# A change to a kernel

A Trainium2 kernel in raw Bass. Each change is traced through the code before it is run; then its result is given, and at the end why.

## The inputs

From the reference program:

~~~python
D_MODEL = 4096
BATCH = 1
SEQ = 256
DEPTH = 1
HEAD_DIM = 128
N_HEADS_A = D_MODEL // (2 * HEAD_DIM)
N_KV_A = N_HEADS_A // 4
GROUP_A = N_HEADS_A // N_KV_A
N_HEADS_B = D_MODEL // (2 * HEAD_DIM)
CMP_LEN = 32
CMP_STRIDE = 16
CMP_HIDDEN = 256
SEL_LEN = 64
TOP_N = 16
WIN = 512
DILATIONS = ((128, 1), (512, 4), (2048, 16))
BLK = 128
SEL_CHUNK = 32
ROPE_THETA = 10000.0
EPS = 1e-6
FORCE_BONUS = 1e4
NEG = -1e30
C_IN = (2 * N_HEADS_A * HEAD_DIM + 3 * N_HEADS_A + 6 * N_KV_A * HEAD_DIM
        + 4 * N_HEADS_B * HEAD_DIM)
kernel_name = "hymba_nsa_dilated_hybrid_block"
_drawn_inputs = setup_inputs
def setup_inputs(seed: int = 0) -> dict:
    key = jax.random.key(seed)
    ks = jax.random.split(key, 14)
    f32 = jnp.float32
    x = jax.random.normal(ks[0], (BATCH, SEQ, D_MODEL), f32)
    offset = jax.random.randint(ks[1], (BATCH, 1), 0, 1024, dtype=jnp.int32)
    positions = (offset + jnp.arange(SEQ, dtype=jnp.int32)[None, :]).astype(jnp.int32)
    pre_norm_w = 1.0 + 0.05 * jax.random.normal(ks[2], (DEPTH, D_MODEL), f32)
    post_norm_w = 1.0 + 0.05 * jax.random.normal(ks[3], (DEPTH, D_MODEL), f32)
    w_in = jax.random.normal(ks[4], (DEPTH, D_MODEL, C_IN), f32) * D_MODEL ** -0.5
    b_gate = 0.01 * jax.random.normal(ks[5], (DEPTH, 3 * N_HEADS_A), f32)
    cmp_pe_k = 0.1 * jax.random.normal(ks[6], (DEPTH, CMP_LEN, HEAD_DIM), f32)
    cmp_pe_v = 0.1 * jax.random.normal(ks[7], (DEPTH, CMP_LEN, HEAD_DIM), f32)
    cmp_wk1 = jax.random.normal(ks[8], (DEPTH, CMP_LEN * HEAD_DIM, CMP_HIDDEN), f32) * (CMP_LEN * HEAD_DIM) ** -0.5
    cmp_wk2 = jax.random.normal(ks[9], (DEPTH, CMP_HIDDEN, HEAD_DIM), f32) * CMP_HIDDEN ** -0.5
    cmp_wv1 = jax.random.normal(ks[10], (DEPTH, CMP_LEN * HEAD_DIM, CMP_HIDDEN), f32) * (CMP_LEN * HEAD_DIM) ** -0.5
    cmp_wv2 = jax.random.normal(ks[11], (DEPTH, CMP_HIDDEN, HEAD_DIM), f32) * CMP_HIDDEN ** -0.5
    mix_width = (N_HEADS_A + N_HEADS_B) * HEAD_DIM
    w_out = jax.random.normal(ks[12], (DEPTH, mix_width, D_MODEL), f32) * mix_width ** -0.5
    return {"x": x, "positions": positions, "pre_norm_w": pre_norm_w, "post_norm_w": post_norm_w,
            "w_in": w_in, "b_gate": b_gate, "cmp_pe_k": cmp_pe_k, "cmp_pe_v": cmp_pe_v,
            "cmp_wk1": cmp_wk1, "cmp_wk2": cmp_wk2, "cmp_wv1": cmp_wv1, "cmp_wv2": cmp_wv2,
            "w_out": w_out}
def setup_inputs(seed=0):
    import zlib
    import numpy as np
    out = dict(_drawn_inputs(seed))
    spreads = {}
    factors = {'b_gate': 25.285, 'cmp_pe_k': 4.866}
    for name, (base, spread) in spreads.items():
        noise = np.random.default_rng([zlib.crc32(name.encode()), seed]).standard_normal(out[name].shape)
        drawn = base * np.exp(spread * noise) if base else spread * noise
        out[name] = __import__('jax').numpy.asarray(drawn.astype(out[name].dtype))
    for name, factor in factors.items():
        out[name] = (out[name] * factor).astype(out[name].dtype)
    return out
~~~

## The kernel

This version passes the check below. Parts that the changes do not touch are left out, as marked.

~~~python
import math
from contextlib import ExitStack
import concourse.bass as bass
import numpy as np
from concourse import mybir
from concourse.alu_op_type import AluOpType as ALU
F32 = mybir.dt.float32
F32R = mybir.dt.float32r
I32 = mybir.dt.int32
ACT = mybir.ActivationFunctionType
AX = mybir.AxisListType
P = 128
D_MODEL, SEQ, HEAD = 4096, 256, 128
TILES = SEQ // P
KB = D_MODEL // P
PAIRS = KB // 2
NC = 512
GROUPS = 4
HPG = 4
N_HEADS = 16
N_GATE = 3 * N_HEADS
CMP_LEN, CMP_STRIDE, CMP_HIDDEN = 32, 16, 256
N_CMP = SEQ // CMP_STRIDE - 1
CMP_PAD = 16
ROW_STEP = 32
SCALE = HEAD ** -0.5
EPS = 1e-6
NEG = -1e30
ROPE_THETA = 10000.0
RAW_SLOTS, SPLIT_SLOTS, LEAD = 4, 4, 3
# ... lines 31 to 35 left out
C_KC, C_VC, C_VW = 2, 3, 4
C_KW, C_CMP, C_QA0 = 5, 6, 7
STARTERS = 2
C_A = 8
C_B = C_A + 2 * GROUPS - 1
C_OUT = C_B + 4 * GROUPS
N_OUT = D_MODEL // NC
FILL_KSL, FILL_HIDDEN, FILL_GATE, FILL_KW, FILL_KC, FILL_VC, FILL_A = 4, 6, 7, (8, 10), 9, 11, 12
FILLS_A, FILLS_FINAL = 11, 2
FILL_B = FILL_A + GROUPS * (FILLS_A + FILLS_FINAL) - FILLS_FINAL
FILLS_B = FILLS_FINAL + 2 + 2 + 3
FILL_LAST = FILL_B + GROUPS * FILLS_B
UNITS_A, UNITS_B = 7, 3
UNIT_B = GROUPS * UNITS_A
UNITS = [(0, 0, 4), (1, 0, 2), (1, 2, 2)]
# ... lines 51 to 60 left out
def build(nc, x, x_t, positions, norm_cols, consts, w_in, w1, w2, post_w, w_out, out):
    ctx = ExitStack()
    with ctx:
        at = [1152]
        def sb(name, shape, dt=F32, offset=None):
            size = 4 * math.prod(shape[1:])
            where = at[0] if offset is None else offset
            if offset is None:
                at[0] += (size + 31) // 32 * 32
            t = nc.alloc_sbuf_tensor_at(name, shape, dt, offset=where)
            return t, where
        x_parts, _ = sb("x_parts", [P, KB, 2, SEQ], F32R)
        x_hi, x_lo = x_parts[:, :, 0, :], x_parts[:, :, 1, :]
        mix_t, region = sb("mix_t", [P, KB, SEQ])
        xt_raw, _ = sb("xt_raw", [P, KB, SEQ], offset=region)
        flat, _ = sb("flat", [P, CMP_LEN, 2, 2, GROUPS * CMP_PAD], F32R, offset=region)
        y, _ = sb("y", [P, TILES, D_MODEL], offset=region)
        raw, _ = sb("raw", [P, RAW_SLOTS, 2, NC])
# ... lines 79 to 88 stand in the diff
        probs_t, pt_off = sb("probs_t", [P, 2, NC])
        mixed, _ = sb("mixed", [P, TILES, NC])
        held_14, _ = sb("held_14", [P, 2, 2, NC], F32R, offset=pt_off)
        wpost, _ = sb("wpost", [P, 2, NC])
        gate_w, _ = sb("gate_w", [P, KB, 2 * N_GATE], F32R, offset=pt_off)
        tok_a, tok_off = sb("tok_a", [P, TILES, NC])
        tok_b, _ = sb("tok_b", [P, TILES, NC])
        held_15, _ = sb("held_15", [P, 2, 2, NC], F32R, offset=tok_off)
        held = {PAIRS - 2: held_14, PAIRS - 1: held_15}
        rot, _ = sb("rot", [P, TILES, NC])
        rot_tmp, _ = sb("rot_tmp", [P, NC])
        cst, _ = sb("cst", [P, CONST_COLS])
        pos_i, _ = sb("pos_i", [P, TILES], I32)
        pos_f, _ = sb("pos_f", [P, TILES])
        trig, _ = sb("trig", [P, 2, TILES, 64])
        turns, vc_off = sb("turns", [P, 2, TILES, 64])
        w2_sb, _ = sb("w2_sb", [P, 2, 2, P])
        halves, _ = sb("halves", [P, 2, CMP_HIDDEN])
        fold, _ = sb("fold", [P, 64])
# ... lines 108 to 115 stand in the diff
        probs_c = rows_c[:, :, :, 0:CMP_PAD]
        negmax, _ = sb("negmax", [P, 4, HPG])
        den, _ = sb("den", [P, 4, HPG])
        rden, _ = sb("rden", [P, 4, HPG])
        weight, _ = sb("weight", [P, 4, HPG])
        cstat, _ = sb("cstat", [P, 4, TILES, HPG])
        stat, _ = sb("stat", [P, 8, TILES])
        scl, _ = sb("scl", [P, 2, TILES])
        ssq, _ = sb("ssq", [P, 2, TILES])
        ssum, _ = sb("ssum", [P, TILES])
        junk, _ = sb("junk", [P, NC])
        gate_sum = junk[0:2 * N_GATE, 0:SEQ]
        assert at[0] <= nc.sbuf_usable_end, at[0]
        norm_w, _ = sb("norm_w", [P, KB])
# ... lines 130 to 137 left out
        ident = const(P)
        causal, dilated = const(384), const(384)
# ... lines 140 to 149 left out
        trans = psum("trans", [P, NC])
        heads = psum("heads", [P, TILES, NC])
        sum_banks = [heads[:, 0, :], heads[:, 1, :], scores[:, :]]
        diag = rot[:, 0, 0:P]
        def sem(name):
            return ctx.enter_context(nc.semaphore(name))
# ... lines 156 to 171 left out
        weights_used = sem("weights_used")
# ... lines 173 to 177 left out
        acc1_free = sem("acc1_free")
        tr_done = sem("tr_done")
        tr_free = sem("tr_free")
        scores_done = sem("scores_done")
        scores_free = sem("scores_free")
        max_ready = sem("max_ready")
# ... lines 184 to 186 left out
        probs_ready = sem("probs_ready")
        heads_done = sem("heads_done")
# ... lines 189 to 193 left out
        mix_ready = sem("mix_ready")
# ... lines 195 to 207 left out
        bias_ready = sem("bias_ready")
        flat_zeroed = sem("flat_zeroed")
        flat_step = sem("flat_step")
# ... lines 211 to 217 stand in the diff
        gelu_ready = sem("gelu_ready")
        tanh_done = sem("tanh_done")
        y_square = sem("y_square")
# ... lines 221 to 241 left out
        def _(sp):
            def load_pair(src, c, n, col, width=NC):
                first = sp.snap(col) if not isinstance(col, int) else col
# ... lines 245 to 258 left out
            for n in range(PAIRS):
                for j, first in enumerate((KSL, VSL)):
                    p = starter(n, j)
                    slot = p % RAW_SLOTS
# ... lines 263 to 302 left out
            def load_residual(col):
                first = sp.snap(col) if not isinstance(col, int) else col
# ... lines 305 to 307 left out
            def load_post(j, c, col):
                first = sp.snap(col)
# ... lines 310 to 329 left out
        def _(pool):
# ... lines 331 to 341 left out
            def rope(src, t, chunk, tile_no):
                pool.wait_ge(acc0_free if t == 0 else acc1_free, chunk + 1)
# ... lines 344 to 348 left out
                nc.gpsimd.tensor_tensor(r4, s4, cos, ALU.mult).then_inc(rope_muls, 1)
                nc.gpsimd.tensor_tensor(m4[:, :, 0, :], s4[:, :, 1, :], sin, ALU.mult).then_inc(rope_muls, 1)
                nc.gpsimd.tensor_tensor(m4[:, :, 1, :], s4[:, :, 0, :], sin, ALU.mult).then_inc(rope_muls, 1)
# ... lines 352 to 359 left out
            for t in range(TILES):
                rope(tok_b, t, C_KSL, t)
            nc.gpsimd.memset(rows_c[:, :, :, :], 0.0).then_inc(rows_zeroed, 1)
            pool.wait_ge(flat_step, 2 * 6)
            nc.gpsimd.memset(gelu_rows[:, :, :, :], 0.0).then_inc(rows_zeroed, 1)
# ... lines 365 to 371 stand in the diff
                for t in range(TILES):
                    rope(tok_a, t, C_A + 1 + 2 * g, 6 + t + 2 * g)
            with pool.Fori(0, GROUPS) as g:
# ... lines 375 to 378 left out
        def _(pe):
            def gemm_pair(c, n, parity, width=NC, hi=x_hi, lo=x_lo, tiles=range(TILES), ready=None, wait_banks=True,
                          at=None, late=None):
                if n == 0 and wait_banks:
                    pe.wait_ge(acc0_free, c - 1)
                    pe.wait_ge(acc1_free, c - 1)
# ... lines 385 to 391 left out
                for kk in range(2):
# ... lines 393 to 396 left out
                    for t in tiles:
                        o = acc[:, parity, t, 0:width]
                        stat_hi, stat_lo = hi[:, k, t * P:(t + 1) * P], lo[:, k, t * P:(t + 1) * P]
                        mov_hi = w_hi[:, s, kk, 0:width] if late is None else late[:, 0, kk, :]
                        mov_lo = w_lo[:, s, kk, 0:width] if late is None else late[:, 1, kk, :]
# ... lines 402 to 409 left out
                if tiles != (0,):
                    last.then_inc(weights_used, 1)
                elif n == PAIRS - 1:
                    last.then_inc(last_tile0, 1)
            def transpose4(src, fill):
                if fill is not None:
                    pe.wait_ge(tr_free, fill)
                for b in range(4):
                    last = nc.tensor.transpose(trans[:, b * P:(b + 1) * P], src[:, b * P:(b + 1) * P], ident)
                last.then_inc(tr_done, 1)
# ... lines 420 to 422 left out
            def unit_scores(u, unit, q_t, keys, fills):
                t, h0, nh = UNITS[u]
                pe.wait_ge(tr_free, fills)
                pe.wait_ge(scores_free, unit)
                nk = P * (t + 1)
                for i in range(nh):
                    last = nc.tensor.matmul(scores[:, i * nk:(i + 1) * nk], q_t[:, h0 + i, t * P:(t + 1) * P],
                                            keys(h0 + i, nk), start=True, stop=True)
                last.then_inc(scores_done, 1)
# ... lines 432 to 438 stand in the diff
                    for b in range(t + 1):
# ... lines 440 to 447 stand in the diff
                    t = n - 1
                    pe.wait_ge(acc0_free if t == 0 else acc1_free, c)
                    transpose4(tok_a[:, t, :], fill + t)
                if n == 3:
                    pe.wait_ge(tr_free, fill + 2)
# ... lines 453 to 460 left out
                if n == 6:
                    pe.wait_ge(probs_ready, unit + 1)
                    pe.wait_ge(tr_free, fill + 4)
                    for t in range(TILES):
                        last = nc.tensor.transpose(trans[:, t * P:(t + 1) * P],
                                                   rows_c[:, t, :, :].rearrange("p h c -> p (h c)"), ident)
# ... lines 467 to 490 stand in the diff
                    unit_scores(u, unit + u, qrot_t, lambda h, nk: k_t[:, 0, h, 0:nk], fill)
# ... lines 492 to 501 stand in the diff
                if n in (6, 10):
                    t = (n - 6) // 4
                    pe.wait_ge(mix_ready, tiles_mixed + t + 1)
# ... lines 505 to 522 left out
            for c, parity in ((C_VC, 0), (C_VW, 1)):
                for n in range(PAIRS):
                    if n in (1, 2):
                        fill = 2 * (c - C_VC) + n - 1
                        pe.wait_ge(acc0_free if n == 1 else acc1_free, c)
# ... lines 528 to 531 left out
            for n in range(PAIRS):
# ... lines 533 to 540 left out
                if n == 0:
                    pe.wait_ge(acc0_free, C_CMP - 1)
                    pe.wait_ge(acc1_free, C_CMP - 1)
# ... lines 544 to 552 left out
            for n in range(PAIRS):
                if n == 2:
                    pe.wait_ge(halves_ready, 1)
                    pe.wait_ge(acc0_free, C_CMP + 1)
                    pe.wait_ge(acc1_free, C_CMP + 1)
                    pe.wait_ge(tr_free, FILL_HIDDEN)
# ... lines 559 to 563 left out
                    last.then_inc(tr_done, 1)
                if n == 3:
                    pe.wait_ge(gate_moved, 2)
                    pe.wait_ge(tr_free, FILL_GATE)
# ... lines 568 to 573 left out
                    last.then_inc(tr_done, 1)
# ... lines 575 to 577 left out
                if n == 7:
                    pe.wait_ge(gelu_ready, 1)
                    pe.wait_ge(w2_landed, 16)
                    pe.wait_ge(tr_free, FILL_KC)
# ... lines 582 to 584 left out
                    last.then_inc(tr_done, 1)
                if n == 9:
                    pe.wait_ge(rows_ready, 1)
                    pe.wait_ge(tr_free, FILL_VC)
# ... lines 589 to 592 left out
                    last.then_inc(tr_done, 1)
                gemm_pair(C_QA0, n, 0)
            def attention_a_chunk(c, g, fill, unit, tiles_rotated):
                for n in range(PAIRS):
                    attention_a(n, c, g, fill, unit, tiles_rotated)
                    gemm_pair(c, n, 1)
            for g in range(GROUPS - 1):
# ... lines 600 to 611 stand in the diff
                    for n in range(PAIRS):
                        if n in (4, 5):
                            rotated(n - 4, 12 + 2 * j + n - 4 + 4 * g, FILL_B + 2 + 2 * j + n - 4 + FILLS_B * g)
                        gemm_pair(C_B + 1 + j + 4 * g, n, (j + 1) % 2)
# ... lines 616 to 638 left out
        def _(act):
# ... lines 640 to 644 left out
            def split(c, n, width=NC):
                act.wait_ge(raw_landed[n % RAW_SLOTS], 16 * (PAIRS // RAW_SLOTS * c + n // RAW_SLOTS + 1))
                if lag(16 * c + n - SPLIT_SLOTS + 1):
                    act.wait_ge(weights_used, 16 * c + (n - SPLIT_SLOTS + 1))
                nc.scalar.activation(w_hi[:, n % SPLIT_SLOTS, :, 0:width], raw[:, n % RAW_SLOTS, :, 0:width],
                                     ACT.Copy).then_inc(hi_ready, 1)
            def evacuate(c, parity, dst, scale):
                act.wait_ge(weights_used, PAIRS * (c + 1))
                nc.scalar.activation(dst, acc[:, parity, 0, :], ACT.Copy, scale=scale).then_inc(acc0_free, 1)
            def take_fill(fill, dst, src=None, scale=1.0):
                act.wait_ge(tr_done, fill + 1)
                src = trans[:, :].rearrange("p (h t) -> p h t", h=HPG) if src is None else src
                nc.scalar.activation(dst, src, ACT.Copy, scale=scale).then_inc(tr_free, 1)
            def exp_unit(u, slot, unit):
                t, h0, nh = UNITS[u]
# ... lines 660 to 668 stand in the diff
                nc.scalar.activation(mixed[:, t, :], tok_b[:, t, :], ACT.Exp, scale=-1.0).then_inc(ez_ready, 1)
            r0, rq0 = scl[:, 0, 0:1], scl[:, 1, 0:1]
            def square_pair(n):
# ... lines 672 to 691 left out
            for p in range(STARTERS * PAIRS + LEAD):
                n = p // STARTERS
                if p == STARTERS * PAIRS + LEAD - 1:
                    act.wait_ge(stats_ready, 1)
                    act.wait_ge(weights_used, STARTERS * PAIRS - 1)
                    nc.scalar.activation(tok_b[:, 0, :], acc[:, 1, 0, :], ACT.Copy, scale=r0).then_inc(acc0_free, 1)
# ... lines 698 to 718 left out
            for n in range(LEAD, PAIRS + LEAD):
                split(C_VW, n)
                if n == LEAD + 1:
                    act.wait_ge(gate_landed, 16)
                    nc.scalar.activation(gate_w[:, :, 0:N_GATE], gate_raw[:, :, :], ACT.Copy).then_inc(gatew_step, 1)
            evacuate(C_VW, 1, v_tok[:, 1, 0, :], r0)
            for p in range(LEAD, 2 * PAIRS + LEAD):
# ... lines 726 to 728 left out
                if p == 2 * PAIRS + LEAD - 1:
                    act.wait_ge(weights_used, 16 * C_KW + beside(PAIRS - 1, 0) + 1)
                    nc.scalar.activation(tok_a[:, 0, :], acc[:, 0, 0, :], ACT.Copy, scale=r0).then_inc(acc0_free, 1)
                split(C_KW, p)
            for n in range(LEAD, PAIRS + LEAD):
                at = n - LEAD
                if at == 4:
                    act.wait_ge(gelu_step, 3)
                    nc.scalar.activation(gelu[:, :], gelu[:, :], ACT.Tanh, scale=math.sqrt(2 / math.pi)
                                         ).then_inc(tanh_done, 1)
                if at in (5, 8):
                    t = (at - 5) // 3
                    take_fill(FILL_KW[t], k_t[:, 1, :, t * P:(t + 1) * P])
# ... lines 742 to 755 stand in the diff
                    nc.scalar.activation(gates[:, :, :, :], gates[:, :, :, :], ACT.Exp, scale=-1.0
                                         ).then_inc(gate_exp, 1)
            evacuate(C_QA0, 0, tok_a[:, 0, :], rq0)
            def attention_a_frame(c, fill, unit):
                for n in range(LEAD, PAIRS + LEAD):
                    at = n - LEAD
                    if at in (1, 2):
                        take_fill(fill + at - 1, qraw_t[:, :, (at - 1) * P:at * P])
# ... lines 764 to 778 stand in the diff
                    split(c, n)
# ... lines 780 to 785 stand in the diff
                mixing_frame(C_A + 1 + 2 * g, 2 * g)
            attention_a_frame(C_B - 1, FILL_B - FILLS_A, UNIT_B - UNITS_A)
            with act.Fori(0, GROUPS) as g:
                mixing_frame(C_B + 4 * g, 2 * (GROUPS - 1) + 2 * g)
                for j in range(2):
                    for n in range(LEAD, PAIRS + LEAD):
                        if n - LEAD in (4, 5):
                            t = n - LEAD - 4
                            dst = qrot_t if j == 0 else k_t[:, 0, :, :]
# ... lines 795 to 806 left out
            def square(n, parity):
                act.wait_ge(weights_used, PAIRS * (C_OUT + n + 1))
                act.wait_ge(acc1_free, C_OUT + n)
# ... lines 810 to 813 left out
                nc.scalar.activation(junk[:, :], acc[:, parity, 1, :], ACT.Square, accum_out=ssq[:, parity, 1:2]
                                     ).then_inc(acc1_free, 1)
            def mix_block(n):
                act.wait_ge(weights_used, PAIRS * (C_OUT - 1) + n + 1)
                act.wait_ge(tr_free, FILL_LAST + (2 if n >= PAIRS - 2 else 0))
# ... lines 819 to 842 left out
            for t in range(TILES):
# ... lines 844 to 852 left out
                nc.scalar.activation(stat[:, 2, t:t + 1], ssq[:, 1, t:t + 1], ACT.Sqrt, bias=stat[:, 0, t:t + 1],
                                     scale=1.0 / D_MODEL).then_inc(root_done, 1)
# ... lines 855 to 862 left out
        def _(dve):
# ... lines 864 to 878 left out
            def take_fill(fill, dst):
                dve.wait_ge(tr_done, fill + 1)
                V.tensor_scalar(dst, trans[:, :].rearrange("p (h t) -> p h t", h=HPG), 1.0, None, ALU.mult
                                ).then_inc(tr_free, 1)
# ... lines 883 to 962 left out
            def flat_rows(i, at):
                if at in (1, 2):
                    take_fill(2 * i + at - 1, k_t[:, i, :, (at - 1) * P:at * P])
                if at in (4, 5):
                    a = at - 4
                    dve.wait_ge(tr_free, 2 * i + 2)
                    src = k_t[:, i, :, :].rearrange("p h (c b) -> p h c b", b=CMP_STRIDE)[:, :, a:a + N_CMP, :]
# ... lines 970 to 998 left out
            for p in range(LEAD, 2 * PAIRS + LEAD):
                if p == 2 * PAIRS + LEAD - 1:
                    dve.wait_ge(weights_used, 16 * C_KW + beside(PAIRS - 1, 0) + 1)
                    V.tensor_scalar(tok_a[:, 1, :], acc[:, 0, 1, :], r[1], None, ALU.mult).then_inc(acc1_free, 1)
                split(C_KW, p)
            dve.wait_ge(weights_used, PAIRS * (C_CMP + 1))
            for v in range(2):
                V.tensor_reduce(halves[:, v, :], acc[:, 1, v, :].rearrange("p (two c) -> p c two", two=2), AX.X, ALU.add
                                ).then_inc(acc0_free if v == 0 else acc1_free, 1)
            V.tensor_copy(gate_sum, scores[0:2 * N_GATE, 0:SEQ]).then_inc(gate_moved, 1)
            for n in range(LEAD, PAIRS + LEAD):
# ... lines 1010 to 1015 left out
                if at == 2:
                    dve.wait_ge(tr_done, FILL_HIDDEN + 1)
                    V.tensor_copy(hidden[:, :], trans[:, 0:CMP_HIDDEN]).then_inc(tr_free, 1)
                if at == 3:
                    dve.wait_ge(tr_done, FILL_GATE + 1)
# ... lines 1021 to 1024 left out
                    last.then_inc(tr_free, 1)
                    dve.wait_ge(tr_free, FILL_HIDDEN + 1)
                    V.tensor_tensor(gelu[:, :], hidden[:, :], hidden[:, :], ALU.mult).then_inc(gelu_step, 1)
                    dve.wait_ge(gelu_step, 1)
                    V.tensor_scalar(gelu[:, :], gelu[:, :], 0.044715, 1.0, ALU.mult, ALU.add).then_inc(gelu_step, 1)
                    dve.wait_ge(gelu_step, 2)
                    V.tensor_tensor(gelu[:, :], gelu[:, :], hidden[:, :], ALU.mult).then_inc(gelu_step, 1)
                if at == 5:
# ... lines 1033 to 1037 left out
                    for j in range(2):
                        src = gelu[:, j * P + 64:(j + 1) * P].rearrange("p (g c) -> p g c", g=GROUPS)
                        last = V.tensor_copy(
                            gelu_rows[:, j, :, :].rearrange("p g (h c) -> p g h c", h=HPG)[:, :, :, 0:CMP_PAD],
                            src.unsqueeze(2).broadcast_to([P, GROUPS, HPG, CMP_PAD]))
                    last.then_inc(rows_ready, 1)
                if at == 8:
                    dve.wait_ge(gate_exp, 1)
                    link(V.tensor_scalar(gates[:, :, :, :], gates[:, :, :, :], 1.0, None, ALU.add))
# ... lines 1047 to 1067 stand in the diff
                dve.wait_ge(recip_done, recips + 1)
                if gate is not None:
                    V.tensor_tensor(weight[:, slot, 0:nh], f, gate, ALU.mult).then_inc(weight_done, 1)
                    f = weight[:, slot, 0:nh]
                    dve.wait_ge(weight_done, weights + 1)
                V.tensor_tensor(p, p, f.unsqueeze(2).broadcast_to([P, nh, nk]), ALU.mult).then_inc(probs_ready, 1)
            def attention_a_frame(c, g, unit):
                for n in range(LEAD, PAIRS + LEAD):
                    at = n - LEAD
                    if at == 3:
                        view = scores[:, 0:TILES * HPG * CMP_PAD].rearrange("p (t h c) -> p t h c", t=TILES, h=HPG)
                        dve.wait_ge(scores_done, unit + 1)
                        for t in range(TILES):
                            last = V.tensor_tensor(probs_c[:, t, :, :], view[:, t, :, :],
                                                   cmp_bias[:, t, :].unsqueeze(1).broadcast_to([P, HPG, CMP_PAD]),
                                                   ALU.add)
                        last.then_inc(scores_free, 1)
                        dve.wait_ge(scores_free, unit + 1)
                        V.tensor_reduce(cstat[:, 0, :, :], probs_c[:, :, :, :], AX.X, ALU.max, negate=True
                                        ).then_inc(cmp_step, 1)
                        dve.wait_ge(cmp_step, 4 * g + 1)
                        V.tensor_tensor(probs_c[:, :, :, :], probs_c[:, :, :, :],
                                        cstat[:, 0, :, :].unsqueeze(3).broadcast_to([P, TILES, HPG, CMP_PAD]), ALU.add
# ... lines 1091 to 1097 stand in the diff
                        V.tensor_reduce(cstat[:, 1, :, :], probs_c[:, :, :, :], AX.X, ALU.add).then_inc(cmp_step, 1)
                        dve.wait_ge(cmp_step, 4 * g + 2)
                        V.reciprocal(cstat[:, 2, :, :], cstat[:, 1, :, :]).then_inc(cmp_step, 1)
                        dve.wait_ge(cmp_step, 4 * g + 3)
                        V.tensor_tensor(cstat[:, 3, :, :], cstat[:, 2, :, :], gates[:, :, bass.ds(HPG * g, HPG), 0],
                                        ALU.mult).then_inc(cmp_step, 1)
                        dve.wait_ge(cmp_step, 4 * g + 4)
                        V.tensor_tensor(probs_c[:, :, :, :], probs_c[:, :, :, :],
                                        cstat[:, 3, :, :].unsqueeze(3).broadcast_to([P, TILES, HPG, CMP_PAD]),
                                        ALU.mult).then_inc(probs_ready, 1)
# ... lines 1108 to 1120 stand in the diff
                    V.tensor_scalar(m, m, 1.0, None, ALU.add).then_inc(silu_step, 1)
                    dve.wait_ge(silu_step, base + 1)
                if step < 2:
                    half = m[:, step * 256:(step + 1) * 256]
# ... lines 1125 to 1151 stand in the diff
                    evacuate(C_B + 1 + j + 4 * g, (j + 1) % 2, tok_a[:, 1, :] if j == 0 else v_tok[:, 0, 1, :], r[1])
                for n in range(LEAD, PAIRS + LEAD):
                    at = n - LEAD
                    if at in (1, 3, 5):
                        u = (at - 1) // 2
                        mask_unit(u, u, UNIT_B + u + UNITS_B * g, dilated)
                    split(C_B + 3 + 4 * g, n)
# ... lines 1159 to 1164 stand in the diff
                V.tensor_tensor(y[:, 1, cols], acc[:, parity, 1, :], wpost[:, parity, :], ALU.mult).then_inc(y_scaled, 1)
                dve.wait_ge(y_square, n + 1)
                V.tensor_tensor(y[:, 0, cols], acc[:, parity, 0, :], wpost[:, parity, :], ALU.mult).then_inc(acc0_free, 1)
                dve.wait_ge(acc1_free, C_OUT + n + 1)
            def mix_rest(n):
                dve.wait_ge(mixhi_ready, n + 1)
                V.tensor_tensor(x_lo[:, 2 * n:2 * n + 2, :], mix_t[:, 2 * n:2 * n + 2, :],
                                x_hi[:, 2 * n:2 * n + 2, :].bitcast(F32), ALU.subtract).then_inc(mix_ready_pairs, 1)
            for n in range(LEAD):
# ... lines 1174 to 1184 stand in the diff
                for j in range(2):
                    for n in range(LEAD, PAIRS + LEAD):
                        split(C_OUT + 1 + j + 2 * i, n)
                    scale_chunk(1 + j + 2 * i, (j + 1) % 2, bass.ds(NC * (1 + j) + 2 * NC * i, NC),
# ... lines 1189 to 1193 left out
            for n in (PAIRS - 2, PAIRS - 1):
                dve.wait_ge(hi_ready, 16 * (C_OUT + N_OUT - 1) + n + 1)
                V.tensor_tensor(held[n][:, 1, :, :], raw[:, n % RAW_SLOTS, :, :], held[n][:, 0, :, :].bitcast(F32),
                                ALU.subtract).then_inc(lo_ready, 1)
# ... lines 1198 to 1201 left out
            V.tensor_scalar(stat[:, 0, :], ssum[:, :], 1.0 / D_MODEL, EPS, ALU.mult, ALU.add).then_inc(bias_ready, 1)
# ... lines 1203 to 1216 left out
            def add_residual(t, pieces):
                for c, end in pieces:
# ... lines 1219 to 1222 left out
                    V.scalar_tensor_tensor(y[:, t, c:end], y[:, t, c:end], r[t], x_tok[:, t, c:end],
                                           ALU.mult, ALU.add).then_inc(y_added, 1)
# ... lines 1225 to 1227 left out
def constants():
    i, j = np.arange(SEQ)[:, None], np.arange(SEQ)[None, :]
    dist = i - j
    causal = np.where(dist >= 0, 0.0, NEG)
# ... lines 1232 to 1272 left out
~~~

## The check

Each version is built for the chip and then run in the instruction-level simulator with its race detector on. The run must end, and the outputs must be finite and agree with the reference within bounds. A version can fail by a data race, a semaphore race, a deadlock, NaN or inf, wrong values, a read of memory that it has not written, or a refusal by the build. The simulator fills memory that was never written with NaN and refuses most reads of bytes that still belong to an earlier tile. The race detector takes semaphore waits and drains, with what follows from them, as order. Queue order serves between TensorE's matmuls and transposes, except in the row-tile case below; on another engine it does not order a compute instruction's write after an earlier compute instruction's read, whatever the distance. It also counts as data races, when nothing orders them, two engines on one PSUM bank and 32-partition quadrant, reads included; two matmuls from different row tiles of one tiling mode into one bank and quadrant; and two Pool instructions in which different Q7 cores both read or both write the same 16 partitions, the cores being counted from each operand's start partition. A wait on an engine's compute instruction covers its earlier compute instructions. Most reads of SBUF or PSUM bytes last written under another tensor's name are refused, padding included.

## Change 1, to the kernel above

~~~diff
--- before.py
+++ after.py
@@ -79,10 +79,16 @@
         w_parts, _ = sb("w_parts", [P, 2, SPLIT_SLOTS, 2, NC], F32R)
         w_hi, w_lo = w_parts[:, 0, :, :, :], w_parts[:, 1, :, :, :]
         k_t, late = sb("k_t", [P, 2, HPG, SEQ])
-        v_tok, _ = sb("v_tok", [P, 2, TILES, NC])
+        v_tok, v_off = sb("v_tok", [P, 2, TILES, NC])
+        v_lo, _ = sb("v_lo", [P, 2, TILES, NC], F32R, offset=v_off)
+        spare = region + 4 * KB // 2 * SEQ
+        v_hi, _ = sb("v_hi", [P, 2, TILES, NC], F32R, offset=spare)
+        pt_parts, _ = sb("pt_parts", [P, 2, 2, NC], F32R, offset=spare + 8 * NC * 2)
         qraw_t, q_off = sb("qraw_t", [P, HPG, SEQ])
         qrot_t, _ = sb("qrot_t", [P, HPG, SEQ])
         probs, p_off = sb("probs", [P, 4, NC])
+        probs_more, _ = sb("probs_more", [P, 2, NC], offset=spare + 16 * NC * 2)
+        unit_probs = [probs[:, i, :] for i in range(4)] + [probs_more[:, i, :] for i in range(2)]
         x_tok, _ = sb("x_tok", [P, TILES, D_MODEL], offset=late)
         blocks, _ = sb("blocks", [P, 2, HPG, N_CMP, CMP_STRIDE], offset=p_off)
         gate_raw, _ = sb("gate_raw", [P, KB, N_GATE], offset=q_off)
@@ -108,8 +114,9 @@
         hidden, _ = sb("hidden", [P, CMP_HIDDEN])
         gelu, _ = sb("gelu", [P, CMP_HIDDEN])
         gelu_rows, _ = sb("gelu_rows", [P, 2, GROUPS, HPG * ROW_STEP], offset=p_off)
-        vc, _ = sb("vc", [P, GROUPS, HPG, HEAD], offset=vc_off)
-        at[0] = vc_off + 4 * GROUPS * HPG * HEAD
+        vc, _ = sb("vc", [P, GROUPS, HEAD], offset=vc_off)
+        pc_t, _ = sb("pc_t", [P, TILES, HPG, P], offset=vc_off + 4 * GROUPS * HEAD)
+        assert at[0] >= vc_off + 4 * GROUPS * HEAD + 4 * TILES * HPG * P
         kc_t, _ = sb("kc_t", [P, GROUPS * CMP_PAD])
         gates, _ = sb("gates", [P, TILES, N_HEADS, 3])
         rows_c, _ = sb("rows_c", [P, TILES, HPG, ROW_STEP])
@@ -211,7 +218,11 @@
         gate_exp = sem("gate_exp")
         rows_zeroed = sem("rows_zeroed")
         rows_ready = sem("rows_ready")
-        vc_zeroed = sem("vc_zeroed")
+        pc_zeroed = sem("pc_zeroed")
+        heads_taken = sem("heads_taken")
+        v_hi_ready = sem("v_hi_ready")
+        v_ready = sem("v_ready")
+        pt_hi_ready = sem("pt_hi_ready")
         cmp_step = sem("cmp_step")
         halves_ready = sem("halves_ready")
         gelu_step = sem("gelu_step")
@@ -365,7 +376,7 @@
             for t in range(TILES):
                 rope(tok_a, t, C_KW, 2 + t)
             pool.wait_ge(tr_done, FILL_VC + 1)
-            nc.gpsimd.memset(vc[:, :, :, :], 0.0).then_inc(vc_zeroed, 1)
+            nc.gpsimd.memset(pc_t[:, :, :, :], 0.0).then_inc(pc_zeroed, 1)
             for t in range(TILES):
                 rope(tok_a, t, C_QA0, 4 + t)
             with pool.Fori(0, GROUPS - 1) as g:
@@ -432,7 +443,7 @@
             def unit_transpose(slot, unit, fill):
                 pe.wait_ge(probs_ready, unit + 1)
                 transpose4(probs[:, slot, :], fill)
-            def unit_values(u, slot, values, fill, first, last_one):
+            def unit_values(u, slot, values, fill):
                 t, h0, nh = UNITS[u]
                 pe.wait_ge(tr_free, fill + 1)
                 for i in range(nh):
@@ -440,8 +451,7 @@
                         blk = i * (t + 1) + b
                         last = nc.tensor.matmul(heads[:, t, (h0 + i) * P:(h0 + i + 1) * P],
                                                 probs_t[:, slot % 2, blk * P:(blk + 1) * P], values(h0 + i, b),
-                                                start=(first and blk == 0), stop=(last_one and b == t),
-                                                skip_group_check=True)
+                                                start=(b == 0), stop=(b == t), skip_group_check=True)
                 return last
             def attention_a(n, c, g, fill, unit, tiles_rotated):
                 if n in (1, 2):
@@ -467,24 +477,46 @@
                     last.then_inc(tr_done, 1)
                 if n == 8:
                     pe.wait_ge(tr_free, fill + 5)
+                    if g > 0:
+                        pe.wait_ge(heads_taken, TILES * g)
+                    for t in range(TILES):
+                        nc.tensor.matmul(heads[:, t, :], vc[:, g, :], pc_t[:, t, :, :].rearrange("p h q -> p (h q)"),
+                                         start=True, stop=False, skip_group_check=True)
+                if n == 11 and g == 0:
+                    pe.wait_ge(v_ready, 2)
+                if 11 <= n:
+                    values_a(n - 11, g, fill)
+                if 10 <= n:
+                    turn_a(n - 10, unit, fill)
                 if 6 <= n <= 11:
                     u = n - 6
                     keys = lambda h, nk: k_t[:, u // 3, g, 0:nk]
                     unit_scores(u % 3, unit + 1 + u, qrot_t, keys, fill + 4)
-                if n == 8:
-                    for t in range(TILES):
-                        nc.tensor.matmul(heads[:, t, :], probs_t[:, 0, t * P:(t + 1) * P],
-                                         vc[:, g, :, :].rearrange("p h d -> p (h d)"),
-                                         start=True, stop=False, skip_group_check=True)
-                if 10 <= n:
-                    u = n - 10
-                    values = lambda h, b: v_tok[:, u // 3, b, bass.ds(P * g, P)]
-                    last = unit_values(u % 3, u, values, fill + 5 + u, False, u >= 3)
-                    if n == PAIRS - 1:
-                        last.then_inc(heads_done, 1)
-                if 9 <= n <= 14:
-                    u = n - 9
-                    unit_transpose(u % 4, unit + 1 + u, fill + 5 + u)
+            def turn_a(u, unit, fill):
+                part = u % 3
+                pe.wait_ge(tr_free, fill + 5 + u)
+                pe.wait_ge(probs_ready, unit + 1 + u + (2 if part == 1 else 1))
+                for h in range(HPG):
+                    if part == 0:
+                        src = unit_probs[u][:, h * P:(h + 1) * P]
+                    else:
+                        blk = 2 * (h % 2) + part - 1
+                        src = unit_probs[u - part + 1 + h // 2][:, blk * P:(blk + 1) * P]
+                    last = nc.tensor.transpose(trans[:, h * P:(h + 1) * P], src, ident)
+                last.then_inc(tr_done, 1)
+            def values_a(u, g, fill):
+                branch, part = u // 3, u % 3
+                t, b = (0, 0) if part == 0 else (1, part - 1)
+                pe.wait_ge(tr_free, fill + 6 + u)
+                stat_hi = v_hi[:, branch, b, g * P:(g + 1) * P]
+                stat_lo = v_lo[:, branch, b, g * P:(g + 1) * P]
+                mov_hi, mov_lo = pt_parts[:, u % 2, 0, :], pt_parts[:, u % 2, 1, :]
+                nc.tensor.matmul(heads[:, t, :], stat_hi, mov_hi, start=False, stop=False, skip_group_check=True)
+                nc.tensor.matmul(heads[:, t, :], stat_hi, mov_lo, start=False, stop=False, skip_group_check=True)
+                last = nc.tensor.matmul(heads[:, t, :], stat_lo, mov_hi, start=False, stop=(u in (3, 5)),
+                                        skip_group_check=True)
+                if u == 5:
+                    last.then_inc(heads_done, 1)
             def attention_b(n, fill, unit):
                 if n in (1, 3, 5):
                     u = (n - 1) // 2
@@ -492,10 +524,11 @@
                 if n in (4, 6, 8):
                     u = (n - 4) // 2
                     unit_transpose(u, unit + u, fill + u)
+                if n == 5:
+                    pe.wait_ge(heads_taken, TILES * GROUPS)
                 if n in (5, 7, 9):
                     u = (n - 5) // 2
-                    last = unit_values(u, u, lambda h, b: v_tok[:, 0, b, h * P:(h + 1) * P], fill + u,
-                                       u < 2, True)
+                    last = unit_values(u, u, lambda h, b: v_tok[:, 0, b, h * P:(h + 1) * P], fill + u)
                     if u == 2:
                         last.then_inc(heads_done, 1)
             def final(n, fill, tiles_mixed):
@@ -600,12 +633,16 @@
                 per = FILLS_A + FILLS_FINAL
                 attention_a_chunk(C_A + 2 * g, g, FILL_A + per * g, UNITS_A * g, 4 + 2 * g)
                 for n in range(PAIRS):
+                    if n == 1:
+                        values_a(5, g, FILL_A + per * g)
                     final(n, FILL_A + FILLS_A + per * g, 2 * g)
                     gemm_pair(C_A + 1 + 2 * g, n, 0)
             attention_a_chunk(C_B - 1, GROUPS - 1, FILL_B - FILLS_A, UNIT_B - UNITS_A, 4 + 2 * (GROUPS - 1))
             for g in range(GROUPS):
                 fill = FILL_B + FILLS_B * g
                 for n in range(PAIRS):
+                    if n == 1 and g == 0:
+                        values_a(5, GROUPS - 1, FILL_B - FILLS_A)
                     final(n, fill, 2 * (GROUPS - 1) + 2 * g)
                     gemm_pair(C_B + 4 * g, n, 0)
                 for j in range(2):
@@ -660,9 +697,9 @@
                 nk = P * (t + 1)
                 act.wait_ge(max_ready, unit + 1)
                 for i in range(nh):
-                    p = probs[:, slot, i * nk:(i + 1) * nk]
-                    last = nc.scalar.activation(p, p, ACT.Exp, bias=negmax[:, slot, i:i + 1],
-                                                accum_out=den[:, slot, i:i + 1])
+                    p = unit_probs[slot][:, i * nk:(i + 1) * nk]
+                    last = nc.scalar.activation(p, p, ACT.Exp, bias=negmax[:, slot % 4, i:i + 1],
+                                                accum_out=den[:, slot % 4, i:i + 1])
                 last.then_inc(exp_done, 1)
             def exp_z(t, c, tile_no):
                 act.wait_ge(acc0_free if t == 0 else acc1_free, c)
@@ -742,14 +779,13 @@
                 if at == 7:
                     take_fill(FILL_KC, kc_t[:, :], trans[:, 0:64], 0.5)
                 if at == 12:
-                    act.wait_ge(tr_done, FILL_VC + 1)
-                    act.wait_ge(vc_zeroed, 1)
-                    for h in range(HPG):
-                        rows = slice(h * ROW_STEP, (h + 1) * ROW_STEP)
-                        last = nc.scalar.activation(vc[rows, :, h, :],
-                                                    trans[rows, :].rearrange("p (g d) -> p g d", g=GROUPS),
-                                                    ACT.Copy, scale=0.5)
-                    last.then_inc(tr_free, 1)
+                    take_fill(FILL_VC, vc[:, :, :], trans[:, :].rearrange("p (g d) -> p g d", g=GROUPS), 0.5)
+                if at in (10, 11):
+                    branch = at - 10
+                    act.wait_ge(weights_used, PAIRS * (C_CMP + 1))
+                    act.wait_ge(acc1_free, C_VW + 1)
+                    nc.scalar.activation(v_hi[:, branch, :, :], v_tok[:, branch, :, :], ACT.Copy
+                                         ).then_inc(v_hi_ready, 1)
                 split(C_QA0, n)
                 if at == 5:
                     act.wait_ge(tr_free, FILL_GATE + 1)
@@ -764,15 +800,23 @@
                     if at in (4, 5):
                         take_fill(fill + at - 2, qrot_t[:, :, (at - 4) * P:(at - 3) * P])
                     if at == 6:
-                        take_fill(fill + 4, probs_t[:, 0, 0:TILES * P], trans[:, 0:TILES * P])
-                    if 9 <= at <= 14:
-                        take_fill(fill + at - 4, probs_t[:, (at - 9) % 2, :], trans[:, :])
+                        act.wait_ge(tr_done, fill + 5)
+                        for h in range(HPG):
+                            rows = slice(h * ROW_STEP, (h + 1) * ROW_STEP)
+                            last = nc.scalar.activation(pc_t[rows, :, h, :],
+                                                        trans[rows, 0:TILES * P].rearrange("p (t q) -> p t q", t=TILES),
+                                                        ACT.Copy)
+                        last.then_inc(tr_free, 1)
+                    if 10 <= at:
+                        u = at - 10
+                        act.wait_ge(tr_done, fill + 6 + u)
+                        nc.scalar.activation(pt_parts[:, u % 2, 0, :], trans[:, :], ACT.Copy).then_inc(pt_hi_ready, 1)
                     split(c, n)
                     if at == 3:
                         act.wait_ge(max_ready, unit + 1)
                         nc.scalar.activation(probs_c[:, :, :, :], probs_c[:, :, :, :], ACT.Exp).then_inc(exp_done, 1)
                     if 6 <= at <= 11:
-                        exp_unit((at - 6) % 3, (at - 6) % 4, unit + 1 + at - 6)
+                        exp_unit((at - 6) % 3, at - 6, unit + 1 + at - 6)
             def mixing_frame(c, tiles_mixed):
                 evacuate(c - 1, 1, tok_b[:, 0, :], r0)
                 for n in range(LEAD, PAIRS + LEAD):
@@ -780,6 +824,7 @@
                     if n - LEAD in (0, 1):
                         exp_z(n - LEAD, c, tiles_mixed + n - LEAD)
                 evacuate(c, 0, tok_a[:, 0, :], rq0)
+            act.wait_ge(pc_zeroed, 1)
             with act.Fori(0, GROUPS - 1) as g:
                 per = FILLS_A + FILLS_FINAL
                 attention_a_frame(C_A + 2 * g, FILL_A + per * g, UNITS_A * g)
@@ -1047,21 +1092,27 @@
                     link(V.reciprocal(gates[:, :, :, :], gates[:, :, :, :]))
                     for t in range(TILES):
                         link(V.tensor_scalar(gates[:, t, :, 0], gates[:, t, :, 0], any_cmp[:, t:t + 1], None, ALU.mult))
+                if at in (10, 11):
+                    branch = at - 10
+                    dve.wait_ge(v_hi_ready, branch + 1)
+                    V.tensor_tensor(v_lo[:, branch, :, :], v_tok[:, branch, :, :], v_hi[:, branch, :, :].bitcast(F32),
+                                    ALU.subtract).then_inc(v_ready, 1)
             evacuate(C_QA0, 0, tok_a[:, 1, :], rq1)
             def mask_unit(u, slot, unit, bias):
                 t, h0, nh = UNITS[u]
                 nk = P * (t + 1)
                 b = (bias[:, 0:P] if t == 0 else bias[:, P:3 * P]).unsqueeze(1).broadcast_to([P, nh, nk])
-                p = probs[:, slot, :].rearrange("p (h n) -> p h n", h=nh)
+                p = unit_probs[slot].rearrange("p (h n) -> p h n", h=nh)
                 dve.wait_ge(scores_done, unit + 1)
                 V.tensor_tensor(p, scores[:, :].rearrange("p (h n) -> p h n", h=nh), b, ALU.add
                                 ).then_inc(scores_free, 1)
                 dve.wait_ge(scores_free, unit + 1)
-                V.tensor_reduce(negmax[:, slot, 0:nh], p, AX.X, ALU.max, negate=True).then_inc(max_ready, 1)
+                V.tensor_reduce(negmax[:, slot % 4, 0:nh], p, AX.X, ALU.max, negate=True).then_inc(max_ready, 1)
             def normalise_unit(u, slot, unit, recips, weights=None, gate=None):
                 t, h0, nh = UNITS[u]
                 nk = P * (t + 1)
-                p = probs[:, slot, :].rearrange("p (h n) -> p h n", h=nh)
+                p = unit_probs[slot].rearrange("p (h n) -> p h n", h=nh)
+                slot = slot % 4
                 f = rden[:, slot, 0:nh]
                 dve.wait_ge(exp_done, unit + 1)
                 V.reciprocal(f, den[:, slot, 0:nh]).then_inc(recip_done, 1)
@@ -1091,7 +1142,12 @@
                                         ).then_inc(max_ready, 1)
                     if 6 <= at <= 11:
                         u = at - 6
-                        mask_unit(u % 3, u % 4, unit + 1 + u, causal)
+                        mask_unit(u % 3, u, unit + 1 + u, causal)
+                    if 10 <= at:
+                        u = at - 10
+                        dve.wait_ge(pt_hi_ready, 6 * g + u + 1)
+                        V.tensor_tensor(pt_parts[:, u % 2, 1, :], trans[:, :], pt_parts[:, u % 2, 0, :].bitcast(F32),
+                                        ALU.subtract).then_inc(tr_free, 1)
                     split(c, n)
                     if at == 4:
                         dve.wait_ge(exp_done, unit + 1)
@@ -1108,13 +1164,13 @@
                     if 7 <= at <= 12:
                         u = at - 7
                         t, h0, nh = UNITS[u % 3]
-                        normalise_unit(u % 3, u % 4, unit + 1 + u, 6 * g + u, 6 * g + u,
+                        normalise_unit(u % 3, u, unit + 1 + u, 6 * g + u, 6 * g + u,
                                        gates[:, t, bass.ds(HPG * g + h0, nh), 1 + u // 3])
-            def mix_tile(at, group):
+            def mix_tile(at, group, turned):
                 if at not in (1, 2, 3, 4, 5, 6):
                     return
                 t, step = (at - 1) // 3, (at - 1) % 3
-                base = 8 * group + 4 * t
+                base = 6 * group + 3 * t if turned else 6 * GROUPS + 8 * (group - GROUPS) + 4 * t
                 m = mixed[:, t, :]
                 if step == 0:
                     dve.wait_ge(ez_ready, 2 * group + t + 1)
@@ -1125,27 +1181,31 @@
                     V.reciprocal(half, half).then_inc(silu_step, 1)
                 else:
                     dve.wait_ge(silu_step, base + 3)
+                    if turned:
+                        V.tensor_tensor(m, m, tok_b[:, t, :], ALU.mult).then_inc(mix_ready, 1)
+                        return
                     V.tensor_tensor(m, m, tok_b[:, t, :], ALU.mult).then_inc(silu_step, 1)
                     dve.wait_ge(silu_step, base + 4)
                     dve.wait_ge(heads_done, group + 1)
                     V.tensor_tensor(m, m, heads[:, t, :], ALU.mult).then_inc(mix_ready, 1)
-            def store_mixed(at, group, fill):
+            def store_mixed(at, group, fill, turned):
                 if at in (6, 10):
                     t = (at - 6) // 4
-                    take_fill(fill + t, mix_t[:, bass.ds(HPG * group, HPG), t * P:(t + 1) * P])
-            def mixing_frame(c, group, fill):
+                    dst = mix_t[:, bass.ds(HPG * group, HPG), t * P:(t + 1) * P]
+                    take_fill(fill + t, dst)
+                    if turned:
+                        dve.wait_ge(tr_free, fill + t + 1)
+                        dve.wait_ge(heads_done, group + 1)
+                        V.tensor_tensor(dst, dst, heads[:, t, :].rearrange("p (h t) -> p h t", h=HPG), ALU.mult
+                                        ).then_inc(heads_taken, 1)
+            def mixing_frame(c, group, fill, turned):
                 evacuate(c - 1, 1, tok_b[:, 1, :], r[1])
                 for n in range(LEAD, PAIRS + LEAD):
-                    store_mixed(n - LEAD, group, fill)
+                    store_mixed(n - LEAD, group, fill, turned)
                     split(c, n)
-                    mix_tile(n - LEAD, group)
+                    mix_tile(n - LEAD, group, turned)
                 evacuate(c, 0, tok_a[:, 1, :], rq1)
-            with dve.Fori(0, GROUPS - 1) as g:
-                attention_a_frame(C_A + 2 * g, g, UNITS_A * g)
-                mixing_frame(C_A + 1 + 2 * g, g, FILL_A + FILLS_A + (FILLS_A + FILLS_FINAL) * g)
-            attention_a_frame(C_B - 1, GROUPS - 1, UNIT_B - UNITS_A)
-            with dve.Fori(0, GROUPS) as g:
-                mixing_frame(C_B + 4 * g, GROUPS - 1 + g, FILL_B + FILLS_B * g)
+            def attention_b_frames(g):
                 for j in range(2):
                     for n in range(LEAD, PAIRS + LEAD):
                         split(C_B + 1 + j + 4 * g, n)
@@ -1159,6 +1219,15 @@
                     if at in (2, 4, 6):
                         u = (at - 2) // 2
                         normalise_unit(u, u, UNIT_B + u + UNITS_B * g, 6 * GROUPS + u + UNITS_B * g)
+            with dve.Fori(0, GROUPS - 1) as g:
+                attention_a_frame(C_A + 2 * g, g, UNITS_A * g)
+                mixing_frame(C_A + 1 + 2 * g, g, FILL_A + FILLS_A + (FILLS_A + FILLS_FINAL) * g, True)
+            attention_a_frame(C_B - 1, GROUPS - 1, UNIT_B - UNITS_A)
+            mixing_frame(C_B, GROUPS - 1, FILL_B, True)
+            with dve.Fori(0, GROUPS - 1) as g:
+                attention_b_frames(g)
+                mixing_frame(C_B + 4 + 4 * g, GROUPS + g, FILL_B + FILLS_B + FILLS_B * g, False)
+            attention_b_frames(GROUPS - 1)
             def scale_chunk(n, parity, cols, uses):
                 dve.wait_ge(weights_used, PAIRS * (C_OUT + n + 1))
                 dve.wait_ge(wpost_landed[parity], 16 * uses)
@@ -1174,11 +1243,11 @@
                 mix_rest(n)
             evacuate(C_OUT - 1, 1, tok_b[:, 1, :], r[1])
             for n in range(LEAD, PAIRS + LEAD):
-                store_mixed(n - LEAD, 2 * GROUPS - 1, FILL_LAST)
+                store_mixed(n - LEAD, 2 * GROUPS - 1, FILL_LAST, False)
                 if n < PAIRS:
                     mix_rest(n)
                 split(C_OUT, n)
-                mix_tile(n - LEAD, 2 * GROUPS - 1)
+                mix_tile(n - LEAD, 2 * GROUPS - 1, False)
             scale_chunk(0, 0, slice(0, NC), 1)
             V.tensor_copy(ssum[:, :], ssq[:, 0, :]).then_inc(ssum_done, 1)
             with dve.Fori(0, (N_OUT - 2) // 2) as i:
~~~

### Trace

1. The hunks in order.
 - Allocations: `v_lo` lies over `v_tok`. `v_hi`, `pt_parts` and `probs_more` are placed from `spare`; `unit_probs` lists six probability slots.
 - `vc` shrinks and `pc_t` follows it at `vc_off`.
 - Semaphores: `vc_zeroed` goes; `pc_zeroed`, `heads_taken`, `v_hi_ready`, `v_ready`, `pt_hi_ready` come.
 - Pool clears `pc_t` instead of `vc`.
 - PE: `unit_values` loses two arguments; `turn_a` and `values_a` replace the A loops; the last `values_a` moves into the following chunk.
 - ACT: `exp_unit` uses six slots; `vc`, `v_hi`, `pc_t` and `pt_parts` are filled.
 - DVE: `v_lo`, the low half of `pt_parts`, six mask slots, a `turned` path in the mixing, the loop over groups regrouped.

2. Sizes of the `spare` tensors, in bytes per partition. `mix_t` is [P, 32, 256] fp32, 32·256·4 = 32768, at `region`. `xt_raw`, `flat` (32·2·2·64·4 = 32768) and `y` (2·4096·4 = 32768) carry `offset=region`, so they do not move `at[0]`. `spare = region + 4 * KB // 2 * SEQ` = region + 64·256 = region + 16384. `v_hi` is 2·2·512·4 = 8192, ending at region + 24576. `pt_parts` starts at `spare + 8 * NC * 2` = region + 24576 and takes 8192, ending at region + 32768. `probs_more` starts at `spare + 16 * NC * 2` = region + 32768 and takes 2·512·4 = 4096.

3. What lives at region + 32768? The next `sb` call without an offset is `raw, _ = sb("raw", [P, RAW_SLOTS, 2, NC])`, placed at `at[0]`, which `mix_t` left at region + 32768 (already a multiple of 32). One `raw` slot is 2·512·4 = 4096 bytes. So `probs_more[:, 0, :]` is `raw[:, 0, 0, :]` and `probs_more[:, 1, :]` is `raw[:, 0, 1, :]`: all of raw slot 0. Whether that slot is idle during the A frames is the open question.

4. Use of raw slot 0 in an A frame. ACT's `split` waits `raw_landed[n % RAW_SLOTS]` at `16 * (PAIRS // RAW_SLOTS * c + n // RAW_SLOTS + 1)` and reads `raw[:, n % RAW_SLOTS, :, 0:width]`. The frame runs n = 3..18 with `split(c, n)` in every trip, so slot 0 serves n = 4, 8, 12 and 16 (pair 0 of the next chunk). The weights stream through it throughout; it is not idle.

5. The new accesses to it. `mask_unit(u % 3, u, ...)` runs for at = 6..11. For u = 4 (at = 10, n = 13) `p` is `probs_more[:, 0, :]`, for u = 5 (at = 11, n = 14) `probs_more[:, 1, :]`. DVE writes it, reads it for `negmax`, ACT exponentiates it in place, DVE normalises at at = 11 and 12, and `turn_a` on PE reads it at n = 14 and 15.

6. Is that ordered against the DMA of pair 16 into slot 0? Pair 12 has been split at at = 9. The slot is then free in the stream's own accounting, so the load of pair 16 is due, and DVE and ACT take its data by `split(c, 16)` at at = 13. The SP loads' waits are left out, but none of those printed increments on the new path (`scores_free`, `max_ready`, `exp_done`, `probs_ready`) belongs to raw's release; the diff has no SP hunk. On the other side, `mask_unit` waits only `scores_done` and its own `scores_free`. DVE meets that DMA's completion only at at = 13, three trips later. Could the load be held until the probabilities are finished? `turn_a(5)` runs at PE n = 15 and the diff gives SP no wait for it. The two sets of accesses to the same bytes stand unordered.

7. How does that show? At u = 4 the DVE write and the DMA write touch the same 2048 bytes per partition. If the DMA lands first, DVE overwrites weights of the next chunk; if DVE writes first, the DMA overwrites the scores and the following reads find bytes written under `raw`. Either way the second write already conflicts, before any read can be refused. The Trainium skill's DMA page says the completion semaphore is the ordering a kernel has, and none stands between these two.

8. Any earlier fault? `pc_t` ends at `vc_off` + 2048 + 4096 = 6144, over `turns` (1024), `w2_sb` (2048), `halves` (2048), `fold` (256) and `hidden`. `pool.wait_ge(tr_done, FILL_VC + 1)` follows the PE work that uses `w2_sb`, which itself needs `rows_ready` and so the end of `hidden`. The printed waits close this.

9. Is `v_hi` written over live `flat`? ACT waits `weights_used` at PAIRS·(C_CMP + 1), the end of the chunk that consumes `flat`, and `acc1_free` at C_VW + 1 for DVE's half of `v_tok`. DVE waits `v_hi_ready` before it overwrites `v_tok` as `v_lo`, and PE waits `v_ready` at 2 on the first group. That place is sound.

10. `pt_parts` alternates on u % 2. ACT waits `tr_done` at fill + 6 + u. At PE trip n = 10 + u, `values_a(u - 1)` is issued before `turn_a(u)`, so that increment covers the reads of u − 2. DVE reads `trans` only after `pt_hi_ready`, so the two readers do not meet in that bank. `values_a(u)` waits `tr_free` at fill + 6 + u, DVE's increment. For u = 0 that is fill + 6, five fills (0..4) and the first turn: consistent with FILLS_A = 11.

11. `pc_t` is cleared before ACT writes its diagonal (`act.wait_ge(pc_zeroed, 1)`), and PE waits `tr_free` fill + 5 before reading it. Before the compressed product overwrites `heads`, `heads_taken` at TILES·g holds PE for g > 0. Progress: `turn_a(4)` at n = 14 needs `probs_ready` at unit + 7, from DVE's at = 12, which needs scores from PE n = 11. No cycle there.

12. Weighing. The overlap of `probs_more` with raw slot 0 is plain arithmetic and is met in the first A group, at u = 4, with weight loads still streaming. An unordered pair of writes comes before any refused read; a refused read or damaged weights are the next possibilities. The forecast is a data race.

Verdict before the run: it fails with a data race (chance of passing: 4 in 100).

### Result

The version read memory that it had not written, or went out of bounds.

~~~text
RuntimeError: Attempt to read data for sbuf tensor probs_more_64 (id: 21) accessed memory that's potentially conflicting with
  - raw_54 (line 70, 
~~~

## Trying a fix

Step 3 found it: the refused read of `probs_more_64`, conflicting with `raw_54`, comes from `spare + 16 * NC * 2`, where `raw` begins. The message is cut. The repair needs 4096 idle bytes; `probs_t` fits exactly, since A groups now use `pt_parts`.

~~~diff
--- before.py
+++ after.py
@@ -88,10 +88,10 @@
         qrot_t, _ = sb("qrot_t", [P, HPG, SEQ])
         probs, p_off = sb("probs", [P, 4, NC])
-        probs_more, _ = sb("probs_more", [P, 2, NC], offset=spare + 16 * NC * 2)
-        unit_probs = [probs[:, i, :] for i in range(4)] + [probs_more[:, i, :] for i in range(2)]
         x_tok, _ = sb("x_tok", [P, TILES, D_MODEL], offset=late)
         blocks, _ = sb("blocks", [P, 2, HPG, N_CMP, CMP_STRIDE], offset=p_off)
         gate_raw, _ = sb("gate_raw", [P, KB, N_GATE], offset=q_off)
         probs_t, pt_off = sb("probs_t", [P, 2, NC])
+        probs_more, _ = sb("probs_more", [P, 2, NC], offset=pt_off)
+        unit_probs = [probs[:, i, :] for i in range(4)] + [probs_more[:, i, :] for i in range(2)]
         mixed, _ = sb("mixed", [P, TILES, NC])
         held_14, _ = sb("held_14", [P, 2, 2, NC], F32R, offset=pt_off)
~~~

`probs_more` leaves `raw` and adds no bytes. `gate_w` is read on PE before the scores that `mask_unit` awaits. After `turn_a(5)`, ACT waits for `tr_done`, so its likely B writes of `probs_t` follow the last reads; `held_14` comes later still. The risk is a hidden fault in the new path past u = 4, such as `pt_parts`, the accumulation in `heads` or the turned mixing, whose printed counts agree. A pass is likely. Chance of passing: 83 in 100.

The patched version passed the check.

The run confirms the new place in the simulator; the patched version was not run on a chip. The patch cures the fault and gives up no part of the change: `probs_t` merely has to stay unused in A groups. That `gate_w` "is read on PE before the scores" is a guess at left-out lines, though the pass agrees with it. `wpost`, also 4096 bytes, is another possible place, but its loads are left out.

## Why change 1 failed

The deciding rule is in the check's text: most reads of bytes last written under another tensor's name are refused. Likely a load wrote the bytes after DVE did; which load and which reader are not named.

Before the change the A probabilities used the four slots of `probs`, under its own name, and in the A frames nothing printed but the weight stream used `raw`.

A chip would be harmed (not run). Both names are the same SBUF bytes, and the Trainium skill's DMA page gives only completion semaphores as order, so weights or probabilities would be overwritten.

The trace in hindsight. Steps 2 to 6 found the right bytes. Step 7 went wrong: "the second write already conflicts, before any read can be refused". Step 12 repeated it. Both assumed, without a printed line to support it, that the race report comes ahead of the refusal. The check's own sentence on bytes written under another tensor's name fits two names such as these directly, since `mask_unit`, `exp_unit` and `normalise_unit` all read `probs_more` after DVE has written it.

Step 7 also treated its two orders alike. If DVE wrote last, the refused read would be the one in `split`, of `raw`. If the DMA wrote last, it would be one of `probs_more`, which is what the message names.

Step 6 looked only at the load for n = 16. Once `split(c, 16)` is done at `at` = 13, slot 0 can be loaded again, with no printed wait that holds this load until `turn_a(4)` and `turn_a(5)` at PE n = 14 and 15 have read `probs_more`. That is a second chance of a data race.

Step 8 also puts `turns` under `pc_t`. `pc_t` starts at `vc_off` + 2048 and `turns` ends at `vc_off` + 1024, so it is `vc` that lies over `turns`; the forecast did not rest on this.

The patched version keeps the `v_hi` placement and the counts that steps 9 to 11 judged sound, and passes.

To carry over. When a tensor is given a hand-computed offset, add its size and compare the end with the end of the region it borrows. If it spills into a buffer under another name that is still in use, weigh a refused read as well as a data race.
